# A change to a kernel

A Trainium2 kernel in raw Bass. Each change is traced through the code before it is run; then its result is given, and at the end why.

## The inputs

From the reference program:

~~~python
D_MODEL = 2048
BATCH = 1
SEQ = 256
DEPTH = 1
HEAD_DIM = 128
N_HEAD_SLOTS = 8
DILATED_GROUPS = ((128, 1), (512, 4), (2048, 16))
N_GROUPS = len(DILATED_GROUPS)
ATTN_WIDTH = N_HEAD_SLOTS * HEAD_DIM
POOL_WINDOWS = (2, 4, 8, 16)
N_POOL_GROUPS = len(POOL_WINDOWS)
POOL_WIDTH = D_MODEL // 2
POOL_GROUP = POOL_WIDTH // N_POOL_GROUPS
N_BRANCHES = 2
SPLIT_SIZES = (N_GROUPS * ATTN_WIDTH,
               N_GROUPS * ATTN_WIDTH,
               N_GROUPS * ATTN_WIDTH,
               ATTN_WIDTH,
               POOL_WIDTH,
               POOL_WIDTH,
               N_BRANCHES * D_MODEL)
IN_WIDTH = sum(SPLIT_SIZES)
DEEPNORM_ALPHA = (2.0 * DEPTH) ** 0.25
DEEPNORM_BETA = (8.0 * DEPTH) ** -0.25
LN_EPS = 1e-5
NEG_INF = -1e30
kernel_name = "hybrid_dilated_attn_pool_gated_deepnorm"
_drawn_inputs = setup_inputs
def setup_inputs(seed: int = 0) -> dict:
    key = jax.random.key(seed)
    ks = jax.random.split(key, 11)
    f32 = jnp.float32
    x = jax.random.normal(ks[0], (BATCH, SEQ, D_MODEL), f32)
    w_in = jax.random.normal(ks[1], (DEPTH, D_MODEL, IN_WIDTH), f32) * D_MODEL ** -0.5
    b_gate = jax.random.normal(ks[2], (DEPTH, N_BRANCHES * D_MODEL), f32) * 0.02
    w_pool = jax.random.normal(ks[3], (DEPTH, N_POOL_GROUPS, POOL_GROUP, POOL_GROUP), f32) * POOL_GROUP ** -0.5
    pool_scale = 1.0 + 0.02 * jax.random.normal(ks[4], (DEPTH, POOL_WIDTH), f32)
    w_proj_attn = jax.random.normal(ks[5], (DEPTH, ATTN_WIDTH, D_MODEL), f32) * ATTN_WIDTH ** -0.5 * DEEPNORM_BETA
    w_proj_pool = jax.random.normal(ks[6], (DEPTH, POOL_WIDTH, D_MODEL), f32) * POOL_WIDTH ** -0.5 * DEEPNORM_BETA
    w_out = jax.random.normal(ks[7], (DEPTH, D_MODEL, D_MODEL), f32) * D_MODEL ** -0.5 * DEEPNORM_BETA
    ln_gamma = 1.0 + 0.02 * jax.random.normal(ks[8], (DEPTH, D_MODEL), f32)
    ln_beta = 0.02 * jax.random.normal(ks[9], (DEPTH, D_MODEL), f32)
    return {"x": x, "w_in": w_in, "b_gate": b_gate, "w_pool": w_pool, "pool_scale": pool_scale,
            "w_proj_attn": w_proj_attn, "w_proj_pool": w_proj_pool, "w_out": w_out,
            "ln_gamma": ln_gamma, "ln_beta": ln_beta}
def setup_inputs(seed=0):
    import zlib
    import numpy as np
    out = dict(_drawn_inputs(seed))
    spreads = {}
    factors = {'b_gate': 8.0,
     'pool_scale': 8.0,
     'w_proj_attn': 3.109,
     'ln_gamma': 2.862,
     'ln_beta': 2.783}
    for name, (base, spread) in spreads.items():
        noise = np.random.default_rng([zlib.crc32(name.encode()), seed]).standard_normal(out[name].shape)
        drawn = base * np.exp(spread * noise) if base else spread * noise
        out[name] = __import__('jax').numpy.asarray(drawn.astype(out[name].dtype))
    for name, factor in factors.items():
        out[name] = (out[name] * factor).astype(out[name].dtype)
    return out
~~~

## The kernel

This version passes the check below. Parts that the changes do not touch are left out, as marked.

~~~python
from contextlib import ExitStack
import numpy as np
import concourse.bass as bass
from concourse import mybir
F32 = mybir.dt.float32
F32R = mybir.dt.float32r
ALU = mybir.AluOpType
ACT = mybir.ActivationFunctionType
P = 128
SEQ = 256
D_MODEL = 2048
HEADS = 8
HEAD_DIM = 128
DILATED = ((128, 1), (512, 4), (2048, 16))
GROUPS = len(DILATED)
POOL_WINDOWS = (2, 4, 8, 16)
POOL_GROUP = 256
POOL_WIDTH = D_MODEL // 2
POOL_TILES = POOL_WIDTH // P
# ... lines 20 to 25 left out
TT = SEQ // P
KT = D_MODEL // P
OT = D_MODEL // P
HALF = KT // 2
CHUNK = KT * P
RING = 3
AHEAD = 2
# ... lines 33 to 35 left out
ABREAST = RING
SIDE_BY_SIDE = 6
BY_CHUNK = 3
# ... lines 39 to 46 stand in the diff
    return -(-GROUPS * (h + 1) // V_GROUP)
def has_values(h):
    return groups_by(h) > groups_by(h - 1)
# ... lines 50 to 59 left out
START = [sum(a_chunks(h) for h in range(before)) for before in range(A_STEPS + 1)]
POOL_MAP = START[A_STEPS]
BANKED = [A_BANKED * h + (j if j < QK else max(j - (a_chunks(h) - A_BANKED), QK))
          for h in range(A_STEPS) for j in range(a_chunks(h))]
def value_runs(group):
    first = group * V_GROUP % V_TILES
    fits = min(V_GROUP, V_TILES - first)
    runs = [(0, first, fits)] + ([(fits, 0, V_GROUP - fits)] if fits < V_GROUP else [])
    return [tuple(P * tile for tile in run) for run in runs]
B_FIRST = POOL_MAP + 1
# ... lines 70 to 76 stand in the diff
FROM = 1
SCORES_AFTER, SOFTMAX_SUM = QK, QK + 1
VALUE_PARTS = [TT * sum(len(value_runs(g)) for g in range(before)) for before in range(groups_by(A_STEPS - 1) + 1)]
# ... lines 80 to 84 left out
assert all(dilation % TT == 0 for _, dilation in DILATED[1:])
TOKENS = np.arange(SEQ).reshape(P, TT).T.reshape(-1)
def banked(n, j):
# ... lines 88 to 95 stand in the diff
        def sem(name):
            return ctx.enter_context(nc.semaphore(name))
        def psum(name, shape):
            return ctx.enter_context(nc.psum_tensor(name, shape, F32))
# ... lines 100 to 103 left out
        def place(at, items):
            made = []
            for name, shape, dt in items:
                made.append(nc.alloc_sbuf_tensor_at(name, [P] + shape, dt, offset=at))
                at += 4 * int(np.prod(shape))
            return at, made
# ... lines 110 to 122 left out
        at, (ya,) = place(at_ya, [("ya", [HEADS, 2, SEQ], F32R)])
        at_p = at
        at, (p_hi, p_lo) = place(at_p, [("p_hi", [POOL_TILES, SEQ], F32R),
                                        ("p_lo", [POOL_TILES, SEQ], F32R)])
        at_szp = at + skew
        at, (szp, corr, gate_f, th_gate, gate, mixed_f, sum_f) = place(at_szp, [
            ("szp", [POOL_TILES, SEQ], F32), ("corr", [2, SEQ], F32), ("gate_f", [2, SEQ], F32),
            ("th_gate", [2, SEQ], F32), ("gate", [2, SEQ], F32), ("mixed_f", [SEQ], F32),
            ("sum_f", [SEQ], F32)])
        at_phase = at
# ... lines 133 to 142 left out
        _, (first_raw,) = place(at_ya + 2048, [("first_raw", [KT * PIECE_COLS], F32)])
        assert at_ya + 2048 + KT * PIECE_COLS * 4 <= at_phase
        _, (zeros,) = place(at_ya, [("zeros", [512], F32R)])
        end_b, (yp, merged) = place(at_phase + (base - at_phase) % LINE, [
# ... lines 147 to 152 stand in the diff
        _, (shift_rows, row_parts) = place(at_szp, [
            ("shift_rows", [TT, P], F32R), ("row_parts", [D_MODEL], F32R)])
# ... lines 155 to 172 stand in the diff
            return (value_ps, mixed_ps)[t] if c % 2 == 0 else attn_ps[:, (2 + t) * 512:(3 + t) * 512]
        HALF_BLOCK = BLOCK // 2
        def last_sum(h):
# ... lines 176 to 180 left out
        tail_landed = sem("tail_landed")
        piece_hi_done = sem("piece_hi_done")
        piece_lo_done = sem("piece_lo_done")
        raw_landed = [sem(f"raw_landed{s}") for s in range(RING)]
# ... lines 185 to 187 left out
        hi_split = sem("hi_split")
        lo_split = sem("lo_split")
        chunk_done = sem("chunk_done")
        act_evac = sem("act_evac")
# ... lines 192 to 197 stand in the diff
        rows_merged = sem("rows_merged")
        merged_turned = sem("merged_turned")
# ... lines 200 to 212 left out
        mixed_free = sem("mixed_free")
        y_split = sem("y_split")
        pool_split = sem("pool_split")
        pool_ready = sem("pool_ready")
        yp_f_ready = sem("yp_f_ready")
        yp_hi_done = sem("yp_hi_done")
        yp_split = sem("yp_split")
        merged_split = sem("merged_split")
# ... lines 221 to 235 left out
        block = ctx.enter_context(nc.Block())
# ... lines 237 to 254 left out
            return k + 1 if q == 0 else PIECES[0][1] + q
        def parts_done(n, q):
# ... lines 257 to 262 stand in the diff
        def _(sp):
            def load(slot, chunk):
                sp.dma_start(w_raw[:, slot, :], stream_d[chunk, :, :]).then_inc(raw_landed[slot], 16)
            for q, (before, upto) in enumerate(PIECES):
                lies = slice(P * before * PIECE_COLS, P * upto * PIECE_COLS)
                sp.dma_start(piece_raw(q), first_d[lies].rearrange("(p c) -> p c", p=P)).then_inc(piece_landed[q], 16)
            for slot in range(RING):
                load(slot, RING + slot)
# ... lines 271 to 277 stand in the diff
                    sp.dma_start(w_raw[:, j, :],
# ... lines 279 to 285 stand in the diff
                t, cols = n // BLOCKS, slice(n % BLOCKS * BLOCK, (n % BLOCKS + 1) * BLOCK)
                sp.dma_start(out_d[t, :, cols], res[:, t, cols]).then_inc(out_landed, 16)
            sp.wait_ge(out_landed, 16 * TT * BLOCKS)
        @block.tensor
        def _(pe):
            mm, turn = nc.tensor.matmul, nc.tensor.transpose
            def product(out, a_hi, a_lo, b_hi, b_lo, first=True, last=True):
                mm(out, a_hi, b_hi, start=first, stop=False)
                mm(out, a_hi, b_lo, start=False, stop=False)
                return mm(out, a_lo, b_hi, start=False, stop=last)
            def k_tiles(slot, ks, moving, lo_count=None):
                for k in ks:
                    bank, tile, first, last = moving(k)
# ... lines 299 to 445 left out
            for i in range(A_STEPS - 1):
                head(i, i == 0)
# ... lines 448 to 498 stand in the diff
                    pe.wait_ge(rows_added, TT * (c - 2) + t + 1)
                return product(block_sum(c, t)[:, :], merged[:, k, 0, tokens], merged[:, k, 1, tokens],
                               out_weights(n, 0)[:, cols], out_weights(n, 1)[:, cols], k == 0, k == KT - 1)
            pe.wait_ge(merged_split, 2 * (BLOCKS - 1))
            for n in range(C_FIRST, CHUNKS - BLOCK_CHUNKS):
                if n == C_FIRST + BLOCK_CHUNKS - 1:
# ... lines 505 to 511 stand in the diff
                if n == C_FIRST:
                    turn_merged(BLOCKS - 1)
# ... lines 514 to 520 stand in the diff
                pe.wait_ge(rows_added, (TT + 2, TT * 3)[h])
                for k in range(KT):
                    n, kk = CHUNKS - BLOCK_CHUNKS + k // BLOCK_KT, k % BLOCK_KT
                    cols = slice(kk * BLOCK + h * HALF_BLOCK, kk * BLOCK + (h + 1) * HALF_BLOCK)
                    done = product(last_sum(h), merged[:, k, 0, P:SEQ], merged[:, k, 1, P:SEQ],
                                   out_weights(n, 0)[:, cols], out_weights(n, 1)[:, cols], k == 0, k == KT - 1)
                done.then_inc(last_rows_done, 1)
# ... lines 528 to 530 left out
            turn(value_ps[0:ROWS, 0:P], shift_parts[:, 1, 0:ROWS], ident[:, :]).then_inc(row_turned, 1)
# ... lines 532 to 537 left out
        def _(act):
# ... lines 539 to 542 left out
            def split_hi(n, j, i, per):
                landed(act, n, j, i, per)
                if n or j >= RING or per:
                    act.wait_ge(chunk_done, FROM + n + j - AHEAD + i * per)
                for half in range(2):
                    hi_part((n + j) % RING, half)
# ... lines 549 to 578 left out
            def head(i, first):
                for j in range(a_chunks(i)):
# ... lines 581 to 591 left out
                    if j in (z_attn_at(i), z_pool_at(i)):
                        act.wait_ge(proj_free, FROM + banked(n, 0) + 1)
                        z = int(j == z_pool_at(i))
                        activation(th_gate[:, z, :], gate_f[:, z, :], ACT.Tanh, scale=0.5).then_inc(tanh_done, 1)
            def mix_correction(i):
                act.wait_ge(mixed_ready, i + 1)
                activation(mixed_corr[:, :], mixed_ps[:, SEQ:2 * SEQ], ACT.Copy).then_inc(mixed_corr_done, 1)
            for i in range(A_STEPS - 1):
                head(i, i == 0)
                mix_correction(i)
# ... lines 602 to 653 stand in the diff
                activation(last_hi[:, cols], w_raw[:, (CHUNKS - 1) % RING, cols], ACT.Copy).then_inc(hi_split, 1)
            activation(rstd[:, 4:5], ident[:, 0:1], ACT.Sqrt)
# ... lines 656 to 659 left out
            activation(shift_rows[0:ROWS, 1, :], value_ps[0:ROWS, 0:P], ACT.Copy).then_inc(shift_rows_ready, 1)
        @block.vector
        def _(dve):
            tt, ts = nc.vector.tensor_tensor, nc.vector.tensor_scalar
            stt, copy = nc.vector.scalar_tensor_tensor, nc.vector.tensor_copy
            class Chain:
                count, per, i = 0, 0, 0
                def ready(self):
                    dve.wait_ge(vec, self.count + (self.i * self.per if self.per else 0))
                def add(self, ins):
                    ins.then_inc(vec, 1)
                    self.count += 1
                def link(self, ins):
                    self.add(ins)
                    self.ready()
# ... lines 675 to 681 left out
            def split_lo(n, j, i, per):
                slot = (n + j) % RING
                for half in range(2):
                    dve.wait_ge(hi_split, 2 * (n + j) + half + 1 + i * (2 * per))
                    lo_part(slot, half)
# ... lines 687 to 810 left out
            def gated_mix(i):
                dve.wait_ge(mixed_corr_done, i + 1)
                tt(mixed_f[:, :], mixed_ps[:, 0:SEQ], mixed_corr[:, :], ALU.add).then_inc(mixed_free, 1)
                dve.wait_ge(mixed_free, FROM + i + 1)
# ... lines 815 to 817 left out
                head(i, i == 0)
                gated_mix(i)
# ... lines 820 to 860 stand in the diff
                    tiles = slice(4 * b + 2 * m, 4 * b + 2 * m + 2)
# ... lines 862 to 881 stand in the diff
                    op0=ALU.mult, op1=ALU.add).then_inc(rows_added, 1)
            def statistics(c, t):
                dve.wait_ge(rows_added, TT * c + t + 1)
                chain.add(nc.vector.bn_stats(stats[:, t, c, :], res[:, t, c * BLOCK:(c + 1) * BLOCK]))
            def times_gamma(c, t):
                at = res[:, t, c * BLOCK:(c + 1) * BLOCK]
                chain.add(tt(at, at, gamma[:, c * BLOCK:(c + 1) * BLOCK], ALU.mult))
            def last_half(h):
                cols = slice((BLOCKS - 1) * BLOCK + h * HALF_BLOCK, (BLOCKS - 1) * BLOCK + (h + 1) * HALF_BLOCK)
                at = res[:, 1, cols]
                dve.wait_ge(last_rows_done, h + 1)
                stt(out=at, in0=at, scalar=ALPHA, in1=last_sum(h), op0=ALU.mult, op1=ALU.add).then_inc(rows_added, 1)
                dve.wait_ge(rows_added, TT * (BLOCKS - 1) + 1 + h + 1)
# ... lines 895 to 913 left out
            def normalise_here(t, c):
# ... lines 915 to 918 left out
                stt(out=at, in0=at, scalar=rstd[:, 2 + t:3 + t], in1=shifted[:, c % 2, :],
                    op0=ALU.mult, op1=ALU.add).then_inc(out_ready, 1)
            def normalise_rows(t, c):
                dve.wait_ge(norm_shift_ready, c)
                at = res[:, t, c * BLOCK:(c + 1) * BLOCK]
                stt(out=at, in0=at, scalar=rstd[:, 2 + t:3 + t], in1=norm_shift(c)[:, :],
                    op0=ALU.mult, op1=ALU.add).then_inc(out_ready, 1)
            def split_rows():
                chain.link(copy(rows_hi[0:ROWS, :].bitcast(F32R), rows[0:ROWS, :]))
                chain.link(ts(rows_signed[0:ROWS, :], rows_hi[0:ROWS, :], row_kind[0:ROWS, 1:2], None, ALU.mult))
                stt(out=row_parts[0:ROWS, :], in0=rows[0:ROWS, :], scalar=row_kind[0:ROWS, 0:1],
                    in1=rows_signed[0:ROWS, :], op0=ALU.mult, op1=ALU.add).then_inc(rows_split, 1)
            chain.link(nc.vector.memset(shift_parts[:, :, :], 1.0))
            for e in range(OT - 1):
                if e == 0:
# ... lines 934 to 951 stand in the diff
                    for t in range(TT):
                        statistics(c, t)
# ... lines 954 to 982 left out
        parts = []
# ... lines 984 to 987 left out
        rows.append(np.concatenate(parts, axis=1))
    return np.ascontiguousarray(np.stack(rows, axis=1))
# ... lines 990 to 1002 left out
def _stream(w_in, w_pool, w_proj_attn, w_proj_pool, w_out):
    cols = _tiles(w_in)
    qkv = GROUPS * HEADS
    z_attn, u_pool, z_pool = 3 * qkv, 3 * qkv + HEADS, 3 * qkv + HEADS + POOL_TILES
    gates = z_pool + POOL_TILES
    stream = np.empty((CHUNKS, P, CHUNK), np.float32)
# ... lines 1009 to 1021 left out
        n += a_chunks(h)
    stream[n] = w_pool.reshape(4, 2, P, POOL_GROUP).transpose(2, 0, 1, 3).reshape(P, CHUNK)
# ... lines 1024 to 1036 stand in the diff
    return np.concatenate([np.concatenate([part[:, before:upto].reshape(P, -1) for part in parts], axis=1).reshape(-1)
                           for before, upto in PIECES])
def kernel(x, w_in, b_gate, w_pool, pool_scale, w_proj_attn, w_proj_pool, w_out, ln_gamma, ln_beta):
# ... lines 1040 to 1042 left out
    w_in, b_gate, w_pool, pool_scale, w_proj_attn, w_proj_pool, w_out, ln_gamma, ln_beta = (
        np.asarray(a)[0] for a in (w_in, b_gate, w_pool, pool_scale, w_proj_attn, w_proj_pool, w_out,
                                   ln_gamma, ln_beta))
    coef, inv = _pool_tables()
    stream = _stream(w_in, w_pool, w_proj_attn, w_proj_pool, w_out)
    arrays = {
# ... lines 1049 to 1056 stand in the diff
        "row_kind": np.array([(0, 1), (1, -1), (0, 1), (0, 1), (1, -1)], np.float32),
        "identity": np.eye(P, dtype=np.float32),
        "mask": _mask(),
# ... lines 1060 to 1073 left out
~~~

## The check

Each version is built for the chip and then run in the instruction-level simulator with its race detector on. The run must end, and the outputs must be finite and agree with the reference within bounds. A version can fail by a data race, a semaphore race, a deadlock, NaN or inf, wrong values, a read of memory that it has not written, or a refusal by the build. The simulator fills memory that was never written with NaN and refuses most reads of bytes that still belong to an earlier tile. The race detector takes semaphore waits and drains, with what follows from them, as order. Queue order serves between TensorE's matmuls and transposes, except in the row-tile case below; on another engine it does not order a compute instruction's write after an earlier compute instruction's read, whatever the distance. It also counts as data races, when nothing orders them, two engines on one PSUM bank and 32-partition quadrant, reads included; two matmuls from different row tiles of one tiling mode into one bank and quadrant; and two Pool instructions in which different Q7 cores both read or both write the same 16 partitions, the cores being counted from each operand's start partition. A wait on an engine's compute instruction covers its earlier compute instructions. Most reads of SBUF or PSUM bytes last written under another tensor's name are refused, padding included.

## Change 1, to the kernel above

~~~diff
--- before.py
+++ after.py
@@ -39,8 +39,10 @@
 APART = (ABREAST - 1, ABREAST)
 PIECE_COLS = SEQ + ABREAST * P
 A_STEPS = HEADS
-GATE_CHUNKS, PROJ_CHUNKS = 4, 2
-SUMS = 2 * (GATE_CHUNKS + PROJ_CHUNKS)
+PATTERNS = ('CCCCCSCC', 'CCSCSCSC', 'CCSCSCSC', 'CCSCSCSC')
+GATES = len(PATTERNS)
+PAIRS = KT // 2
+PROJ_CHUNKS = 2
 QK, V_GROUP, V_CHUNKS, V_TILES = 2 * GROUPS, 4, 4, 6
 A_BANKED = QK + 3
 def groups_by(h):
@@ -70,7 +72,7 @@
 BLOCK = 512
 ROWS = 5
 BLOCKS = D_MODEL // BLOCK
-C_FIRST = B_FIRST + BLOCKS * SUMS
+C_FIRST = B_FIRST + GATES * PAIRS + 2 * BLOCKS * PROJ_CHUNKS
 CHUNKS = C_FIRST + OT
 BLOCK_CHUNKS = OT // BLOCKS
 BLOCK_KT = KT // BLOCK_CHUNKS
@@ -88,8 +90,29 @@
     return BANKED[n + j]
 def bank_of(n, j):
     return BANKED[n + j] % 2
-def sum_at(b, kind):
-    return B_FIRST + b * SUMS + (0, GATE_CHUNKS, 2 * GATE_CHUNKS, 2 * GATE_CHUNKS + PROJ_CHUNKS)[kind]
+COMBINED = max(row.count("S") for row in PATTERNS)
+def pairs_of(g):
+    row, seven = PATTERNS[g], PAIRS - COMBINED
+    kept = [pair for pair in range(PAIRS) if pair not in range(seven, seven + row.count("S"))]
+    made = list(range(seven, seven + row.count("S")))
+    return [(letter == "S", made.pop(0) if letter == "S" else kept.pop(0)) for letter in row]
+def gate_chunk(g):
+    return B_FIRST + g // 2 * (2 * PAIRS + 4 * PROJ_CHUNKS) + g % 2 * PAIRS
+def proj_chunk(b, side):
+    return gate_chunk(b // 2 * 2 + 1) + PAIRS + (b % 2 * 2 + side) * PROJ_CHUNKS
+WHOLE, RAW, SUMS = range(3)
+def b_items():
+    kinds = {n: (WHOLE,) for n in range(CHUNKS)}
+    for g in range(GATES):
+        kinds.update({gate_chunk(g) + p: (RAW, SUMS) for p, (seven, _) in enumerate(pairs_of(g)) if seven})
+    return [(kind, n) for n in range(CHUNKS) for kind in kinds[n]]
+ITEMS = b_items()
+ITEM = [next(i for i, (_, of) in enumerate(ITEMS) if of == n) for n in range(CHUNKS)] + [len(ITEMS)]
+C_ITEM = ITEM[C_FIRST]
+def sevens(i):
+    return sum(kind == SUMS for kind, _ in ITEMS[:i])
+def sevens_end(g):
+    return max(ITEM[gate_chunk(g) + p] for p, (seven, _) in enumerate(pairs_of(g)) if seven) + 2
 def layer_kernel(nc, first_d, x_d, stream_d, bias_d, scale_d, gamma_d, rows_d, row_kind_d, ident_d, mask_d,
                  coef_d, inv_d, beta_d, out_d):
     with ExitStack() as ctx:
@@ -147,6 +170,11 @@
             ("yp", [POOL_TILES, 2, SEQ], F32R), ("merged", [OT, 2, SEQ], F32R)])
         _, (yp_f,) = place(end_b - 2 * 2 * SEQ * 4, [("yp_f", [2, 2 * SEQ], F32)])
         _, (res,) = place(at_p, [("res", [TT, D_MODEL], F32)])
+        _, (gate_rows,) = place(at_p, [("gate_rows", [2, 2, TT, BLOCK], F32)])
+        at_merged = end_b - OT * 2 * SEQ * 4
+        _, (x_f, s_f) = place(at_merged, [("x_f", [COMBINED * 2, SEQ], F32), ("s_f", [4, COMBINED, P], F32)])
+        _, (x_sums,) = place(at_merged + OT * SEQ * 4, [("x_sums", [4, COMBINED, 2, P], F32R)])
+        assert 4 * COMBINED * 2 * P * 4 <= OT * SEQ * 4 - 2 * 2 * SEQ * 4
         _, (gamma, rows) = place(at_ya, [("gamma", [D_MODEL], F32), ("rows", [D_MODEL], F32)])
         _, (rows_hi, rows_signed) = place(at_phase, [
             ("rows_hi", [D_MODEL], F32), ("rows_signed", [D_MODEL], F32)])
@@ -155,18 +183,27 @@
         _, (last_hi, last_lo, beta, shifted) = place(base, [
             ("last_hi", [CHUNK], F32R), ("last_lo", [CHUNK], F32R), ("beta", [D_MODEL], F32),
             ("shifted", [2, BLOCK], F32)])
-        _, (gate_rows, bias_rows) = place(at_szp, [
-            ("gate_rows", [2, TT, BLOCK], F32), ("bias_rows", [2, 2, BLOCK], F32)])
-        assert at_szp + 4 * (2 * TT * BLOCK + 2 * 2 * BLOCK) <= at_phase
+        at_bias = at_szp + POOL_TILES * SEQ * 4
+        _, (bias_rows,) = place(at_bias, [("bias_rows", [2, 2, BLOCK], F32)])
+        assert at_bias + 4 * 2 * 2 * BLOCK <= at_phase
         assert max(end_a, end_b) <= nc.sbuf_usable_end, (end_a, end_b, nc.sbuf_usable_end)
         proj_ps = psum("proj_ps", [P, 2, 512])
         attn_ps = psum("attn_ps", [P, 4 * 512])
         value_ps = psum("value_ps", [P, 512])
         mixed_ps = psum("mixed_ps", [P, 512])
         v_ps = (attn_ps[:, 1536:1536 + V_GROUP * P], value_ps[:, 0:V_GROUP * P])
-        def part_sum(kind, t):
-            return (proj_ps[:, t, :], (value_ps, mixed_ps)[t][:, :], attn_ps[:, t * 512:(t + 1) * 512],
-                    attn_ps[:, (2 + t) * 512:(3 + t) * 512])[kind]
+        def low_bank(n):
+            return proj_ps[:, n, :] if n < 2 else (value_ps, mixed_ps)[n - 2][:, :]
+        def high_bank(n):
+            return attn_ps[:, n * 512:(n + 1) * 512]
+        def gate_sum(g, t, n):
+            return (low_bank, high_bank)[g % 2](2 * n + t)
+        def seven_sum(g, n):
+            return (high_bank, low_bank)[g % 2](n)
+        def proj_sum(b, side, t):
+            if side == 0:
+                return low_bank(t)
+            return (low_bank, high_bank)[b % 2](2 + t)
         def turned_rows(m):
             return attn_ps[:, m * 512:(m + 1) * 512]
         def block_sum(c, t):
@@ -192,6 +229,11 @@
         tanh_done = sem("tanh_done")
         proj_free = sem("proj_free")
         bias_landed = [sem(f"bias_landed{s}") for s in range(2)]
+        combos_made = sem("combos_made")
+        combos_hi_done = sem("combos_hi_done")
+        combos_split = sem("combos_split")
+        sums_ready = sem("sums_ready")
+        sevens_added = sem("sevens_added")
         gate_biased = sem("gate_biased")
         gate_tanh = sem("gate_tanh")
         rows_gated = sem("rows_gated")
@@ -257,6 +299,10 @@
             return q * ABREAST + n + 1 if q < BY_CHUNK else BY_CHUNK * (ABREAST - 1) + q + 1
         def apart(j):
             return attn_ps[:, (j - APART[0]) * 512:(j - APART[0] + 1) * 512]
+        def half_cols(kind, half):
+            if kind == RAW:
+                return slice(BLOCK * (half + 1), BLOCK * (2 * half + 2))
+            return slice(half * HALF * P, (half + 1) * HALF * P)
         def landed(eng, n, j, i, per):
             eng.wait_ge(raw_landed[(n + j) % RING], 16 * ((n + j) // RING) + i * (16 * per // RING))
         @block.sync
@@ -271,7 +317,7 @@
             for dst, src in ((mask[:, :, :], mask_d), (ident[:, :], ident_d), (coef[:, :], coef_d),
                              (pool_scale[:, :], scale_d), (inv[:, :, :], inv_d)):
                 sp.dma_start(dst, src).then_inc(consts_landed, 16)
-            whole = (CHUNKS - RING) // RING
+            whole = B_FIRST // RING
             with sp.Fori(1, whole) as i:
                 for j in range(RING):
                     sp.wait_ge(lo_split, i * (2 * RING) + 2 * (j + 1))
@@ -279,7 +325,7 @@
                                  stream_d[bass.ds(i * RING + (RING + j), 1), :, :]
                                  .rearrange("a p n -> (a p) n")).then_inc(raw_landed[j], 16)
             for n in range(RING * (whole + 1), CHUNKS):
-                sp.wait_ge(lo_split, 2 * (n - RING + 1))
+                sp.wait_ge(lo_split, 2 * ITEM[n - RING + 1])
                 load(n % RING, n)
             for n in range(TT * BLOCKS):
                 sp.wait_ge(out_ready, n + 1)
@@ -448,51 +494,112 @@
             head(A_STEPS - 1, False)
             pool_map()
             mix(A_STEPS - 1)
-            def token_sums(b, kind):
-                stationary, k_of = ((xt, KT), (xt, KT), (ya, HALF), (yp, HALF))[kind]
-                for c in range(k_of // BLOCK_KT):
-                    n = sum_at(b, kind) + c
+            def weights(i, block):
+                cols = slice(block * BLOCK, (block + 1) * BLOCK)
+                return w_hi[:, i % RING, cols], w_lo[:, i % RING, cols]
+            def activations(k, t):
+                tokens = slice(t * P, (t + 1) * P)
+                return xt[:, k, 0, tokens], xt[:, k, 1, tokens]
+            def combo(c, pair):
+                s = pair - (PAIRS - COMBINED)
+                return x_sums[:, c - 1, s, 0, :], x_sums[:, c - 1, s, 1, :]
+            def whole_pair(g, p, pair):
+                i = ITEM[gate_chunk(g) + p]
+                for a in range(2):
+                    pe.wait_ge(lo_split, 2 * i + a + 1)
+                    for n in range(2):
+                        if g == 0 and p == 0 and a == 0 and n == 1:
+                            pe.wait_ge(mixed_free, FROM + A_STEPS)
+                        for t in range(TT):
+                            done = product(gate_sum(g, t, n), *activations(2 * pair + a, t),
+                                           *weights(i, (1 - n, 2 + n)[a]),
+                                           p == 0 and a == 0, p == PAIRS - 1 and a == 1)
+                done.then_inc(chunk_done, 1)
+            def seven_products(g, p, pair, first, last):
+                i, k = ITEM[gate_chunk(g) + p], 2 * pair
+                pe.wait_ge(lo_split, 2 * i + 1)
+                product(seven_sum(g, 0), *activations(k, 0), *weights(i, 1), first, last)
+                pe.wait_ge(lo_split, 2 * i + 2)
+                product(gate_sum(g, 0, 0), *activations(k + 1, 0), *weights(i, 2), False, False)
+                product(gate_sum(g, 0, 1), *combo(4, pair), *weights(i, 3), False, False).then_inc(chunk_done, 1)
+                i += 1
+                pe.wait_ge(lo_split, 2 * i + 1)
+                product(seven_sum(g, 2), *combo(3, pair), *weights(i, 0), first, last)
+                product(seven_sum(g, 3), *combo(1, pair), *weights(i, 1), first, last)
+                pe.wait_ge(lo_split, 2 * i + 2)
+                product(gate_sum(g, 1, 0), *activations(k + 1, 1), *weights(i, 2), False, False)
+                product(seven_sum(g, 1), *combo(2, pair), *weights(i, 3), first, last).then_inc(chunk_done, 1)
+            def gate_block(g):
+                pairs = pairs_of(g)
+                made = [pair for seven, pair in pairs if seven]
+                for p, (seven, pair) in enumerate(pairs):
+                    if not seven:
+                        whole_pair(g, p, pair)
+                        if p == 0 and g == 2:
+                            turn_merged(1)
+                        continue
+                    if pair == made[0]:
+                        if g == 0:
+                            pe.wait_ge(combos_split, 1)
+                            pe.wait_ge(yp_f_ready, POOL_TILES // 2)
+                        elif g % 2 == 1:
+                            pe.wait_ge(gate_biased, 4 * g)
+                        else:
+                            pe.wait_ge(rows_gated, TT * 2 * g)
+                            pe.wait_ge(merged_split, 2 * g)
+                    seven_products(g, p, pair, pair == made[0], pair == made[-1])
+            def proj_block(b, side):
+                stationary = (ya, yp)[side]
+                for c in range(PROJ_CHUNKS):
+                    i = ITEM[proj_chunk(b, side) + c]
                     for kk in range(BLOCK_KT):
-                        k, cols = c * BLOCK_KT + kk, slice(kk * BLOCK, (kk + 1) * BLOCK)
+                        k = c * BLOCK_KT + kk
                         if kk % 2 == 0:
-                            pe.wait_ge(lo_split, 2 * n + kk // 2 + 1)
+                            pe.wait_ge(lo_split, 2 * i + kk // 2 + 1)
                         for t in range(TT):
                             tokens = slice(t * P, (t + 1) * P)
-                            done = product(part_sum(kind, t), stationary[:, k, 0, tokens], stationary[:, k, 1, tokens],
-                                           w_hi[:, n % RING, cols], w_lo[:, n % RING, cols], k == 0, k == k_of - 1)
+                            done = product(proj_sum(b, side, t), stationary[:, k, 0, tokens],
+                                           stationary[:, k, 1, tokens], *weights(i, kk), k == 0, k == HALF - 1)
                     done.then_inc(chunk_done, 1)
-                    if kind == 0 and c == 0 and b > 0:
+                    if b % 2 == 1 and side == 0 and c == 0:
                         turn_merged(b - 1)
             def turn_merged(b):
                 pe.wait_ge(rows_merged, TT * (b + 1))
+                pe.wait_ge(gate_biased, 4 * (b // 2 * 2 + 2))
+                pe.wait_ge(merged_split, 2 * b)
                 for m in range(2):
                     for f in range(2):
                         for t in range(TT):
                             cols = slice((2 * m + f) * P, (2 * m + f + 1) * P)
                             done = turn(turned_rows(m)[:, f * SEQ + t * P:f * SEQ + (t + 1) * P],
-                                        gate_rows[:, 0, t, cols], ident[:, :])
+                                        gate_rows[:, 0, b % 2, t, cols], ident[:, :])
                     done.then_inc(merged_turned, 1)
             pe.wait_ge(proj_free, FROM + A_STEPS * A_BANKED)
-            for b in range(BLOCKS):
-                pe.wait_ge(gate_biased, 2 * TT * b)
-                token_sums(b, 0)
-                if b == 0:
-                    pe.wait_ge(mixed_free, FROM + A_STEPS)
-                token_sums(b, 1)
-                if b == 0:
-                    pe.wait_ge(y_split, HEADS)
-                    pe.wait_ge(yp_split, POOL_TILES // 2)
-                pe.wait_ge(merged_split, 2 * b)
-                token_sums(b, 2)
-                pe.wait_ge(rows_gated, 2 * TT * b)
-                token_sums(b, 3)
+            for q in range(2):
+                if q == 1:
+                    pe.wait_ge(rows_gated, TT * 3)
+                gate_block(2 * q)
+                pe.wait_ge(sevens_added, 4 * (2 * q + 1))
+                gate_block(2 * q + 1)
+                pe.wait_ge(sevens_added, 4 * (2 * q + 2))
+                for b in (2 * q, 2 * q + 1):
+                    if b == 0:
+                        pe.wait_ge(y_split, HEADS)
+                    if b % 2 == 1:
+                        pe.wait_ge(rows_gated, TT * (2 * b - 1))
+                    proj_block(b, 0)
+                    if b == 0:
+                        pe.wait_ge(yp_split, POOL_TILES // 2)
+                    if b % 2 == 1:
+                        pe.wait_ge(gate_biased, 4 * (2 * q + 2))
+                    proj_block(b, 1)
             def out_weights(n, part):
-                return (last_hi, last_lo)[part][:, :] if n == CHUNKS - 1 else (w_hi, w_lo)[part][:, n % RING, :]
+                return (last_hi, last_lo)[part][:, :] if n == CHUNKS - 1 else (w_hi, w_lo)[part][:, ITEM[n] % RING, :]
             def out_products(n, kk, t):
                 c, k = (n - C_FIRST) // BLOCK_CHUNKS, (n - C_FIRST) % BLOCK_CHUNKS * BLOCK_KT + kk
                 cols, tokens = slice(kk * BLOCK, (kk + 1) * BLOCK), slice(t * P, (t + 1) * P)
                 if k == 0 and c == 0:
-                    pe.wait_ge(gate_biased, 2 * TT * BLOCKS)
+                    pe.wait_ge(rows_gated, 2 * TT * (BLOCKS - 1))
                 if k == 0 and c == 1:
                     pe.wait_ge(rows_gated, 2 * TT * BLOCKS)
                 if k == 0 and c >= 2:
@@ -505,7 +612,7 @@
                     pe.wait_ge(merged_split, 2 * BLOCKS)
                 for kk in range(BLOCK_KT):
                     if kk % 2 == 0:
-                        pe.wait_ge(lo_split, 2 * n + kk // 2 + 1)
+                        pe.wait_ge(lo_split, 2 * ITEM[n] + kk // 2 + 1)
                     for t in range(TT):
                         done = out_products(n, kk, t)
                 done.then_inc(chunk_done, 1)
@@ -514,7 +621,7 @@
             for n in range(CHUNKS - BLOCK_CHUNKS, CHUNKS):
                 for kk in range(BLOCK_KT):
                     if kk % 2 == 0:
-                        pe.wait_ge(lo_split, 2 * n + kk // 2 + 1)
+                        pe.wait_ge(lo_split, 2 * ITEM[n] + kk // 2 + 1)
                     done = out_products(n, kk, 0)
             done.then_inc(first_rows_done, 1)
             for h in range(2):
@@ -602,52 +709,66 @@
             head(A_STEPS - 1, False)
             split_hi(POOL_MAP, AHEAD, 0, 0)
             act.wait_ge(chunk_done, FROM + POOL_MAP + 1)
-            act.dma_start(res[:, :, :], x_d).then_inc(tail_landed, 16)
             mix_correction(A_STEPS - 1)
-            for g in range(POOL_TILES // 2):
-                act.wait_ge(yp_f_ready, g + 1)
-                activation(yp[:, 2 * g:2 * g + 2, 0, :],
-                           yp_f[:, g % 2, :].rearrange("p (m s) -> p m s", m=2), ACT.Copy).then_inc(yp_hi_done, 1)
+            def yp_hi_parts():
+                for g in range(POOL_TILES // 2):
+                    act.wait_ge(yp_f_ready, g + 1)
+                    activation(yp[:, 2 * g:2 * g + 2, 0, :],
+                               yp_f[:, g % 2, :].rearrange("p (m s) -> p m s", m=2), ACT.Copy).then_inc(yp_hi_done, 1)
+            def combo_hi_parts():
+                act.wait_ge(combos_made, 4)
+                activation(x_sums[:, :, :, 0, :].rearrange("p c s t -> p (c s) t"),
+                           s_f[:, :, :, :].rearrange("p c s t -> p (c s) t"), ACT.Copy).then_inc(combos_hi_done, 1)
+            def hi_parts(i):
+                kind, n = ITEMS[i]
+                if kind != SUMS:
+                    act.wait_ge(raw_landed[n % RING], 16 * (n // RING))
+                act.wait_ge(chunk_done, FROM + i - AHEAD)
+                for half in range(2):
+                    if kind == SUMS:
+                        act.wait_ge(sums_ready, 2 * sevens(i) + half + 1)
+                    cols = half_cols(kind, half)
+                    activation(w_hi[:, i % RING, cols], w_raw[:, n % RING, cols], ACT.Copy).then_inc(hi_split, 1)
             def load_bias(b):
                 act.dma_start(bias_rows[:, b % 2, :, :], bias_d[b, :, :, :]).then_inc(bias_landed[b % 2], 16)
-            def gate_tanhs(b, g):
-                for t in range(TT):
-                    act.wait_ge(gate_biased, (2 * b + g) * TT + t + 1)
-                    activation(gate_rows[:, g, t, :], gate_rows[:, g, t, :], ACT.Tanh, scale=0.5).then_inc(gate_tanh, 1)
+            def gate_tanhs(g):
+                for n in range(2):
+                    for t in range(TT):
+                        act.wait_ge(gate_biased, 4 * g + 2 * n + t + 1)
+                        at = gate_rows[:, g % 2, n, t, :]
+                        activation(at, at, ACT.Tanh, scale=0.5).then_inc(gate_tanh, 1)
             def merged_hi_parts(b):
                 for m in range(2):
                     act.wait_ge(merged_turned, 2 * b + m + 1)
                     activation(merged[:, 4 * b + 2 * m:4 * b + 2 * m + 2, 0, :],
                                turned_rows(m).rearrange("p (f s) -> p f s", f=2),
                                ACT.Copy, scale=0.5).then_inc(merged_hi_done, 1)
-            for b in range(2):
-                load_bias(b)
-            for b in range(BLOCKS):
-                for j in range(SUMS):
-                    split_hi(sum_at(b, 0) + j, AHEAD, 0, 0)
-                    if j == 1 and b > 0:
-                        merged_hi_parts(b - 1)
-                    if j == GATE_CHUNKS:
-                        gate_tanhs(b, 0)
-                    if j == 2 * GATE_CHUNKS:
-                        gate_tanhs(b, 1)
-                        if b + 2 < BLOCKS:
-                            load_bias(b + 2)
-            act.wait_ge(chunk_done, FROM + C_FIRST)
+            for i in range(B_FIRST, C_ITEM):
+                hi_parts(i + AHEAD)
+                if i == B_FIRST:
+                    combo_hi_parts()
+                if i == B_FIRST + 1:
+                    yp_hi_parts()
+                    for g in range(2):
+                        load_bias(g)
+                for g in range(GATES):
+                    if i == ITEM[gate_chunk(g) + PAIRS]:
+                        gate_tanhs(g)
+                        if g + 2 < GATES:
+                            load_bias(g + 2)
+                for b in range(BLOCKS - 1):
+                    if i == ITEM[proj_chunk(b, 1) + PROJ_CHUNKS + 1]:
+                        merged_hi_parts(b)
+            act.wait_ge(chunk_done, FROM + C_ITEM)
             act.dma_start(gamma[:, :], gamma_d).then_inc(tail_landed, 16)
             act.dma_start(beta[:, :], beta_d).then_inc(tail_landed, 16)
             act.dma_start(rows[0:ROWS, :], rows_d).then_inc(tail_landed, 16)
             act.dma_start(row_kind[0:ROWS, 0:2], row_kind_d).then_inc(tail_landed, 16)
-            whole = (OT - AHEAD) // RING
-            for j in range(RING):
-                split_hi(C_FIRST, j + AHEAD, 0, 0)
-                if j == 1:
+            for e in range(OT - 1 - AHEAD):
+                hi_parts(C_ITEM + e + AHEAD)
+                if e == 1:
                     merged_hi_parts(BLOCKS - 1)
-            with act.Fori(1, whole) as i:
-                for j in range(RING):
-                    split_hi(C_FIRST, j + AHEAD, i, RING)
-            for e in range(whole * RING + AHEAD, OT - 1):
-                split_hi(C_FIRST, e, 0, 0)
+                    act.dma_start(res[:, :, :], x_d).then_inc(tail_landed, 16)
             landed(act, CHUNKS - 1, 0, 0, 0)
             for half in range(2):
                 cols = slice(half * HALF * P, (half + 1) * HALF * P)
@@ -820,41 +941,93 @@
             head(A_STEPS - 1, False)
             split_lo(POOL_MAP, AHEAD, 0, 0)
             gated_mix(A_STEPS - 1)
-            chain.per = 0
-            for g in range(POOL_TILES // 2):
-                if g < POOL_TILES // 2 - 1:
-                    dve.wait_ge(pool_ready, g + 1)
-                else:
-                    dve.wait_ge(chunk_done, FROM + POOL_MAP + 1)
+            def gated_pool():
+                for g in range(POOL_TILES // 2):
+                    if g < POOL_TILES // 2 - 1:
+                        dve.wait_ge(pool_ready, g + 1)
+                    else:
+                        dve.wait_ge(chunk_done, FROM + POOL_MAP + 1)
+                    if g >= 2:
+                        dve.wait_ge(yp_split, g - 1)
+                    tt(yp_f[:, g % 2, :], attn_ps[:, g * 512:(g + 1) * 512],
+                       szp[:, 2 * g:2 * g + 2, :].rearrange("p a s -> p (a s)"), ALU.mult).then_inc(yp_f_ready, 1)
+                    if g % 2 == 1:
+                        for b in (g - 1, g):
+                            dve.wait_ge(yp_hi_done, b + 1)
+                            tt(yp[:, 2 * b:2 * b + 2, 1, :], yp_f[:, b % 2, :].rearrange("p (m s) -> p m s", m=2),
+                               yp[:, 2 * b:2 * b + 2, 0, :].bitcast(F32), ALU.subtract).then_inc(yp_split, 1)
+            def make_combos():
+                tiles = slice(KT - 2 * COMBINED, KT)
+                chain.link(tt(x_f[:, :, :], xt[:, tiles, 0, :].bitcast(F32), xt[:, tiles, 1, :].bitcast(F32), ALU.add))
+                quarters = x_f[:, :, :].rearrange("p (s a) (t c) -> p a t s c", a=2, t=2)
+                a11, a12, a21, a22 = quarters[:, 0, 0], quarters[:, 1, 0], quarters[:, 0, 1], quarters[:, 1, 1]
+                tt(s_f[:, 0, :, :], a21, a22, ALU.add).then_inc(combos_made, 1)
+                tt(s_f[:, 2, :, :], a11, a21, ALU.subtract).then_inc(combos_made, 1)
+                dve.wait_ge(combos_made, 1)
+                tt(s_f[:, 1, :, :], s_f[:, 0, :, :], a11, ALU.subtract).then_inc(combos_made, 1)
+                dve.wait_ge(combos_made, 3)
+                tt(s_f[:, 3, :, :], a12, s_f[:, 1, :, :], ALU.subtract).then_inc(combos_made, 1)
+            def combo_lo_parts():
+                dve.wait_ge(combos_hi_done, 1)
+                tt(x_sums[:, :, :, 1, :].rearrange("p c s t -> p (c s) t"),
+                   s_f[:, :, :, :].rearrange("p c s t -> p (c s) t"),
+                   x_sums[:, :, :, 0, :].rearrange("p c s t -> p (c s) t").bitcast(F32),
+                   ALU.subtract).then_inc(combos_split, 1)
+            def lo_parts(i):
+                kind, n = ITEMS[i]
+                for half in range(2):
+                    dve.wait_ge(hi_split, 2 * i + half + 1)
+                    cols = half_cols(kind, half)
+                    tt(w_lo[:, i % RING, cols], w_raw[:, n % RING, cols], w_hi[:, i % RING, cols].bitcast(F32),
+                       ALU.subtract).then_inc(lo_split, 1)
+                if kind == RAW:
+                    sum_weights(i)
+            def sum_weights(i):
+                raw = w_raw[:, ITEMS[i][1] % RING, :].rearrange("p (b c) -> p b c", c=BLOCK)
+                t3, t1, t4, t2 = (raw[:, block, :] for block in range(4))
+                dve.wait_ge(lo_split, 2 * i + 2)
+                chain.add(tt(t1, t3, t1, ALU.subtract))
+                tt(t3, t2, t3, ALU.subtract).then_inc(sums_ready, 1)
+                chain.ready()
+                chain.link(tt(t2, t2, t1, ALU.subtract))
+                tt(t4, t4, t2, ALU.subtract).then_inc(sums_ready, 1)
+            def add_sevens(g):
+                at = gate_rows[:, g % 2, :, :, :]
+                e11, e21, e12, e22 = at[:, 0, 0, :], at[:, 0, 1, :], at[:, 1, 0, :], at[:, 1, 1, :]
+                first, second = bias_rows[:, g % 2, 0, :], bias_rows[:, g % 2, 1, :]
+                dve.wait_ge(bias_landed[g % 2], 16 * (g // 2 + 1))
                 if g >= 2:
-                    dve.wait_ge(yp_split, g - 1)
-                tt(yp_f[:, g % 2, :], attn_ps[:, g * 512:(g + 1) * 512],
-                   szp[:, 2 * g:2 * g + 2, :].rearrange("p a s -> p (a s)"), ALU.mult).then_inc(yp_f_ready, 1)
-                if g % 2 == 1:
-                    for b in (g - 1, g):
-                        dve.wait_ge(yp_hi_done, b + 1)
-                        tt(yp[:, 2 * b:2 * b + 2, 1, :], yp_f[:, b % 2, :].rearrange("p (m s) -> p m s", m=2),
-                           yp[:, 2 * b:2 * b + 2, 0, :].bitcast(F32), ALU.subtract).then_inc(yp_split, 1)
-            def add_bias(b, g):
-                dve.wait_ge(chunk_done, FROM + sum_at(b, g + 1))
-                dve.wait_ge(bias_landed[b % 2], 16 * (b // 2 + 1))
-                if b > 0:
-                    dve.wait_ge(merged_turned, 2 * b)
+                    dve.wait_ge(merged_turned, 4)
+                chain.add(tt(second, second, first, ALU.subtract))
+                dve.wait_ge(chunk_done, FROM + sevens_end(g))
+                tt(e11, seven_sum(g, 0), first, ALU.add).then_inc(sevens_added, 1)
+                dve.wait_ge(sevens_added, 4 * g + 1)
+                tt(e12, seven_sum(g, 1), e11, ALU.add).then_inc(sevens_added, 1)
+                chain.ready()
+                tt(e22, seven_sum(g, 3), second, ALU.add).then_inc(sevens_added, 1)
+                dve.wait_ge(sevens_added, 4 * g + 2)
+                tt(e21, seven_sum(g, 2), e12, ALU.add).then_inc(sevens_added, 1)
+                dve.wait_ge(sevens_added, 4 * g + 4)
+                chain.add(tt(e12, e12, e22, ALU.add))
+                chain.link(tt(e22, e22, e21, ALU.add))
+            def add_gate_sums(g):
+                dve.wait_ge(chunk_done, FROM + ITEM[gate_chunk(g) + PAIRS])
+                for n in range(2):
+                    for t in range(TT):
+                        at = gate_rows[:, g % 2, n, t, :]
+                        tt(at, gate_sum(g, t, n), at, ALU.add).then_inc(gate_biased, 1)
+            def times_gate(b, side):
+                dve.wait_ge(chunk_done, FROM + ITEM[proj_chunk(b, side) + PROJ_CHUNKS])
+                dve.wait_ge(gate_tanh, 4 * (b // 2 * 2 + side + 1))
                 for t in range(TT):
-                    tt(gate_rows[:, g, t, :], part_sum(g, t), bias_rows[:, b % 2, g, :],
-                       ALU.add).then_inc(gate_biased, 1)
-            def times_gate(b, g):
-                dve.wait_ge(chunk_done, FROM + (sum_at(b, 3) if g == 0 else sum_at(b + 1, 0)))
-                dve.wait_ge(gate_tanh, (2 * b + g + 1) * TT)
-                for t in range(TT):
-                    at = gate_rows[:, g, t, :]
-                    stt(out=at, in0=at, scalar=1.0, in1=part_sum(2 + g, t),
+                    at = gate_rows[:, side, b % 2, t, :]
+                    stt(out=at, in0=at, scalar=1.0, in1=proj_sum(b, side, t),
                         op0=ALU.add, op1=ALU.mult).then_inc(rows_gated, 1)
             def branches_summed(b):
                 for t in range(TT):
                     dve.wait_ge(rows_gated, 2 * TT * b + TT + t + 1)
-                    tt(gate_rows[:, 0, t, :], gate_rows[:, 0, t, :], gate_rows[:, 1, t, :],
-                       ALU.add).then_inc(rows_merged, 1)
+                    at = gate_rows[:, 0, b % 2, t, :]
+                    tt(at, at, gate_rows[:, 1, b % 2, t, :], ALU.add).then_inc(rows_merged, 1)
             def merged_lo_parts(b):
                 for m in range(2):
                     dve.wait_ge(merged_hi_done, 2 * b + m + 1)
@@ -862,20 +1035,27 @@
                     stt(out=merged[:, tiles, 1, :], in0=turned_rows(m).rearrange("p (f s) -> p f s", f=2), scalar=0.5,
                         in1=merged[:, tiles, 0, :].bitcast(F32), op0=ALU.mult,
                         op1=ALU.subtract).then_inc(merged_split, 1)
-            for b in range(BLOCKS):
-                for j in range(SUMS):
-                    if j == 0 and b > 0:
-                        times_gate(b - 1, 1)
-                        branches_summed(b - 1)
-                    if j == GATE_CHUNKS:
-                        add_bias(b, 0)
-                    if j == 2 * GATE_CHUNKS:
-                        add_bias(b, 1)
-                    if j == 2 * GATE_CHUNKS + PROJ_CHUNKS:
-                        times_gate(b, 0)
-                    split_lo(sum_at(b, 0) + j, AHEAD, 0, 0)
-                    if j == 1 and b > 0:
-                        merged_lo_parts(b - 1)
+            for i in range(B_FIRST, C_ITEM):
+                for g in range(GATES):
+                    if i == sevens_end(g):
+                        add_sevens(g)
+                    if i == ITEM[gate_chunk(g) + PAIRS]:
+                        add_gate_sums(g)
+                for b in range(BLOCKS):
+                    for side in range(2):
+                        if i == ITEM[proj_chunk(b, side) + PROJ_CHUNKS]:
+                            times_gate(b, side)
+                            if side == 1:
+                                branches_summed(b)
+                lo_parts(i + AHEAD)
+                if i == B_FIRST:
+                    make_combos()
+                if i == B_FIRST + 1:
+                    combo_lo_parts()
+                    gated_pool()
+                for b in range(BLOCKS - 1):
+                    if i == ITEM[proj_chunk(b, 1) + PROJ_CHUNKS + 1]:
+                        merged_lo_parts(b)
             def add_rows(c, t):
                 at = res[:, t, c * BLOCK:(c + 1) * BLOCK]
                 stt(out=at, in0=at, scalar=ALPHA, in1=block_sum(c, t)[:, :],
@@ -934,18 +1114,18 @@
                     times_gate(BLOCKS - 1, 1)
                     branches_summed(BLOCKS - 1)
                 if e + AHEAD < OT - 1:
-                    split_lo(C_FIRST, e + AHEAD, 0, 0)
+                    lo_parts(C_ITEM + e + AHEAD)
                 if e == 1:
                     merged_lo_parts(BLOCKS - 1)
                 if e + AHEAD == OT - 1:
                     for half in range(2):
                         cols = slice(half * HALF * P, (half + 1) * HALF * P)
-                        dve.wait_ge(hi_split, 2 * (CHUNKS - 1) + half + 1)
+                        dve.wait_ge(hi_split, 2 * ITEM[CHUNKS - 1] + half + 1)
                         tt(last_lo[:, cols], w_raw[:, (CHUNKS - 1) % RING, cols], last_hi[:, cols].bitcast(F32),
                            ALU.subtract).then_inc(lo_split, 1)
                 if e % BLOCK_CHUNKS == BLOCK_CHUNKS - 1:
                     c = e // BLOCK_CHUNKS
-                    dve.wait_ge(chunk_done, FROM + C_FIRST + e + 1)
+                    dve.wait_ge(chunk_done, FROM + C_ITEM + e + 1)
                     dve.wait_ge(tail_landed, 16 * 5)
                     for t in range(TT):
                         add_rows(c, t)
@@ -1024,13 +1204,16 @@
     n += 1
     def by_columns(w):
         return w.reshape(-1, BLOCK_KT, P, BLOCKS, BLOCK).transpose(3, 0, 2, 1, 4).reshape(BLOCKS, -1, P, CHUNK)
-    halves = [w_in[:, (gates + g * OT) * P:(gates + (g + 1) * OT) * P] for g in range(2)]
-    parts = [by_columns(w) for w in (*halves, w_proj_attn, w_proj_pool)]
-    for b in range(BLOCKS):
-        for part in parts:
-            stream[n:n + len(part[b])] = part[b]
-            n += len(part[b])
-    stream[n:] = by_columns(w_out).reshape(OT, P, CHUNK)
+    for g in range(GATES):
+        first = gates * P + g % 2 * D_MODEL + g // 2 * 2 * BLOCK
+        quarters = w_in[:, first:first + 2 * BLOCK].reshape(PAIRS, 2, P, 2, BLOCK)
+        for p, (_, pair) in enumerate(pairs_of(g)):
+            of = quarters[pair]
+            stream[gate_chunk(g) + p] = np.concatenate([of[0, :, 1], of[0, :, 0], of[1, :, 0], of[1, :, 1]], axis=1)
+    for side, part in enumerate(by_columns(w) for w in (w_proj_attn, w_proj_pool)):
+        for b in range(BLOCKS):
+            stream[proj_chunk(b, side):proj_chunk(b, side) + PROJ_CHUNKS] = part[b]
+    stream[C_FIRST:] = by_columns(w_out).reshape(OT, P, CHUNK)
     return stream
 def _first(xt, stream):
     parts = [xt.transpose(1, 0, 2)] + [stream[n].reshape(P, KT, P) for n in range(ABREAST)]
@@ -1049,8 +1232,8 @@
         "first": _first(x.T.reshape(KT, P, SEQ), stream),
         "x_rows": x.reshape(TT, P, D_MODEL).transpose(1, 0, 2),
         "weights": stream,
-        "gate_bias": np.broadcast_to(b_gate.reshape(2, BLOCKS, BLOCK).transpose(1, 0, 2)[:, None],
-                                     (BLOCKS, P, 2, BLOCK)),
+        "gate_bias": np.broadcast_to(b_gate.reshape(2, 2, 2, BLOCK).transpose(1, 0, 2, 3).reshape(GATES, 1, 2, BLOCK),
+                                     (GATES, P, 2, BLOCK)),
         "pool_scale": pool_scale.reshape(POOL_TILES, P).T,
         "gamma_row": ln_gamma.reshape(1, D_MODEL).repeat(P, axis=0),
         "rows": np.stack([ln_gamma, ln_gamma, ln_gamma, ln_beta, ln_beta]),
~~~

### Trace

1. Hunks in order.
- Constants: `PATTERNS`, `GATES` 4, `PAIRS` 8; `C_FIRST` is re-expressed.
- Helpers: `pairs_of`, `gate_chunk`, `proj_chunk`, `ITEMS`/`ITEM`, `sevens`, `sevens_end`.
- SBUF: `gate_rows` moves to `at_p`; `x_f`, `s_f`, `x_sums` lie on `merged`; `bias_rows` stays above `szp`.
- PSUM views: `gate_sum`, `seven_sum`, `proj_sum` over the eight banks.
- Five new semaphores; `half_cols`.
- SP: the loop is shortened and load waits use `ITEM`.
- PE: `whole_pair`, `seven_products`, `proj_block`; moved waits.
- ACT: item-based `hi_parts`, combination splits, the `res` load moved.
- DVE: `make_combos`, `sum_weights`, `add_sevens`, `add_gate_sums`; `chain.per = 0` removed.
- Host: stream order and bias layout.

2. Counts. A phase: 72 banked chunks plus 6 value groups of 4 give `POOL_MAP` 96 and `B_FIRST` 97. New `C_FIRST` = 97 + 32 + 16 = 145, equal to the old 97 + 48. Gate chunks start at 97, 105, 121, 129, and projections at 113 and 137, ending at 145. The S counts are 1, 3, 3, 3, so ten extra items; `C_ITEM` is 155. Host and device use the same functions, so the stream agrees.

3. Does the SP loop still meet its tail? `whole` = 97 // 3 = 32. If the loop's end is exclusive, as the old tail start `RING * (whole + 1)` implies, it ends on chunk 98 and the tail begins at 99. The wait for chunk 99 is `2 * ITEM[97]` = 194, which is chunk 96 finished. Around the first S (chunk 102), chunk 105 waits `2 * ITEM[103]` = 2 * 104, so both items of chunk 102 have been split before its slot is refilled. The refill is safe.

4. Item slots: `hi_parts(i)` waits `FROM + i - AHEAD`, so items up to i - 3 are consumed. Each whole pair increments `chunk_done` once, a seven pair twice (once per item), a projection chunk once. Consistent.

5. Algebra. The stream order is W12, W11, W21, W22. `sum_weights` makes T1 = W12 - W11, T3 = W22 - W12, T2 = W22 - T1, T4 = W21 - T2. `make_combos` gives S1 = A21 + A22, S2 = S1 - A11, S3 = A11 - A21, S4 = A12 - S2. These match the seven-product scheme. In `add_sevens`, e12 = P1 + S2·T2, e21 = e12 + S3·T3, and e22 = S1·T1 plus bias difference. Then e12 gains e22, and e22 gains e21. The A22·T4 product should be subtracted with T4 = T2 - W21; here T4 is W21 - T2, so it is added. Values are right if the order holds.

6. Placement. `x_f` and `s_f` take 6144 bytes each, below the 16384 offset of `x_sums`; `x_sums` takes 12288 and ends exactly where `yp_f` begins. `merged` for block 2 starts at 16384 and is written after gate 3's products, so `x_sums` is dead by then. `gate_rows` is 16384 bytes, the size of `p_hi` plus `p_lo`, and `res` is loaded after `merged_hi_parts(BLOCKS - 1)`, whose wait follows the last turns out of `gate_rows`. No overlap trouble seen there.

7. `make_combos` on DVE: S1 is waited on by `combos_made` 1 and S2 by 3, before their readers. `x_f` is linked. No operand is overwritten while an earlier one reads it. Clean.

8. `sum_weights(i)`, first trip i = 102 (gate 0, p = 5, raw chunk 102, slot 0). Entry: `dve.wait_ge(lo_split, 2 * i + 2)` covers this engine's own low-part reads; ACT's reads are covered by the `hi_split` waits in `lo_parts`. Then:
 - first: `chain.add(tt(t1, t3, t1, ALU.subtract))` reads block 0 and block 1, writes block 1, increments `vec`.
 - second: `tt(t3, t2, t3, ALU.subtract).then_inc(sums_ready, 1)` reads blocks 3 and 0, writes block 0.
 Question: what orders the second's write of block 0 after the first's read of block 0? `Chain.add` only does `ins.then_inc(vec, 1)` and `self.count += 1`; the wait lives in `ready`, which comes after the second instruction. The `lo_split` wait precedes both. Queue order on this engine does not order a write after an earlier read under the stated check. Nothing else stands between them. This is an unordered write after read on `w_raw[:, 0, 0:512]`.

9. The next pair in the same function: `chain.ready()` waits for the first instruction's `vec` only. Then `chain.link(tt(t2, t2, t1, ...))` writes block 3, which the second instruction reads as `t2`. The second increments `sums_ready`, and DVE never waits on that. A second unordered write after read. `tt(t4, t4, t2)` follows the link and is ordered.

10. Could an outside wait order either? ACT waits on `sums_ready` in `hi_parts` for the sums item, and DVE learns of it through `hi_split` only in the following `lo_parts`, after all four instructions. It does not reach back.

11. `add_sevens(g)`: `chain.add(tt(e12, e12, e22, ALU.add))` reads e22; `chain.link(tt(e22, e22, e21, ALU.add))` writes e22 immediately after, again with no wait between. Same fault, repeated for four gates. The guard in the pool code, `dve.wait_ge(yp_split, g - 1)` before rewriting `yp_f`, shows an own-engine wait doing what is missing here.

12. Is anything certain to stop the run earlier? For gate 0, PE's S pair needs `combos_split` 1 and `yp_f_ready` 4, both produced by DVE at i = 98, after `lo_parts(100)`. PE needs only the whole pairs up to then, with their items available, so no cycle. `sums_ready` is incremented at the end of `lo_parts` for item 102, before `lo_parts(103)` waits on ACT. `sevens_added` 4 is reached by DVE at i = 104, before `lo_parts(106)`; PE needs items 102 and 103 for it. Gate 1's first S waits `gate_biased` 4, produced at i = 106 before `lo_parts(108)`. No deadlock shows.

13. Banks for gate 0: the sums use `proj_ps`, `value_ps`, `mixed_ps`; the seven sums use the `attn_ps` banks after `yp_f_ready` 4 frees them. `mixed_ps` waits on `mixed_free`. New operands are two SBUF or one PSUM plus one SBUF, legal for VectorE. The removal of `chain.per = 0` depends on lines left out.

14. Forecast: the first fault met is the unguarded overwrite of `t3` in `sum_weights` at item 102. It is present in program order on every schedule, and the repeats at `t2` and `e22` back it. The values would likely come out right, so the failure is one of ordering: a data race. The remaining doubt is whether the detector passes over these close same-engine pairs.

Verdict before the run: it fails with a data race (chance of passing: 8 in 100).

### Result

The version passed the check. It also gave the right result on a Trainium2 chip.

## Why change 1 passed

A near version deadlocked:

~~~text
DeadlockException: Deadlock detected!
simulate(): machine quiescent with 16 timeline(s) still parked — deadlock:
  core 0 I-257: parked on SemWait { wait: SyncWait { sync_type: semaphore, id: 119, ant_name: Some("lo_split"), wait_mode: sem_ge_imm, wait_value: Some(298), wait_reg: None }, receive_overhead_ns: 0 }
  core 0 I-5041: parked on SemWait { wait: SyncWait { sync_type: semaphore, id: 130, ant_name: Some("sevens_added"), wait_mode: sem_ge_imm, wait_value: Some(16), wait_reg: None }, receive_overhead_ns: 12 }
[cut]
~~~

From that version to this one:

~~~diff
--- before.py
+++ after.py
@@ -998,5 +998,5 @@
                 dve.wait_ge(bias_landed[g % 2], 16 * (g // 2 + 1))
                 if g >= 2:
-                    dve.wait_ge(merged_turned, 2 * g)
+                    dve.wait_ge(merged_turned, 4)
                 chain.add(tt(second, second, first, ALU.subtract))
                 dve.wait_ge(chunk_done, FROM + sevens_end(g))
~~~

The place where the near version broke is the reuse of `gate_rows` by gates 2 and 3. `add_sevens` overwrites rows that the first two blocks' transposes still need, so it waits `dve.wait_ge(merged_turned, 4)`. `turn_merged` adds 2 per block, so 4 means blocks 0 and 1 are turned out of side 0. Each also waited `rows_merged`, up to 4, so `branches_summed` has finished reading side 1. One bound therefore serves both gates, and PE runs `turn_merged(1)` after the first pair of gate 2.

With `2 * g`, gate 3 asked for 6. The next two counts come from `turn_merged(2)` in `proj_block(3, 0)`, behind `pe.wait_ge(sevens_added, 4 * (2 * q + 2))`, which is 16 at q = 1. The last four `sevens_added` counts come from the very `add_sevens(3)` that waits: a cycle. The message shows the wait for 16, I-5041, likely PE's. I-257, likely SP's, waits for `lo_split` 298: gate 3's `sevens_end` is 146, where DVE has split items through 147, giving 296.

The deciding rule, that a wait must not need an increment queued behind its own result, comes from the code; the two printed waits fit it, though the printed part of the message does not show the wait on `merged_turned`.

The trace in hindsight. No step visited `dve.wait_ge(merged_turned, 4)`. Step 12 traced the gate waits only for gates 0 and 1 and generalised; step 6 checked where `gate_rows` lies and that `res` replaces it late enough, but not its reuse by gates 2 and 3. Counting two per `turn_merged` and placing the calls in PE order would have shown that 4 is both enough and reachable.

Steps 8, 9 and 11 went wrong in calling races, and step 14's forecast of a data race rests on them and falls with them. In all three the later instruction also reads the bytes it overwrites: `tt(t3, t2, t3, ALU.subtract)`, `tt(t2, t2, t1, ALU.subtract)`, `tt(e22, e22, e21, ALU.add)`. The code shows that in-place form. The detector likely lets the engine's own later read replace the earlier one; neither the stated check nor the Trainium skill says so, and the literal check wording points the other way. The `yp_f` comparison in step 11 is not alike: that write does not read its target. The passing version contains all three pairs, and the simulator reported none; the chip's result was right, which by itself proves no ordering rule.

To carry over. When a buffer's reuse bound is tied to a group index, count the increments at each later group's trip, and check that none lies behind a wait for what the waiting code itself produces. Before calling a same-engine overwrite a race, note whether the writer also reads those bytes in place, since three such pairs passed here.
